# A change to a kernel

A Trainium2 kernel in raw Bass. Each change is traced through the code before it is run; then its result is given, and at the end why.

## The inputs

From the reference program:

~~~python
D_MODEL = 2048
BATCH = 1
SEQ = 256
DEPTH = 1
DEC_BATCH = 8
DEC_SEQ = 8
PAST_LEN = 1024
PAGE_SIZE = 128
HEAD_DIM = 64
RW_WIDTH = D_MODEL // 2
RW_HEADS = RW_WIDTH // HEAD_DIM
AT_WIDTH = D_MODEL - RW_WIDTH
AT_HEADS = AT_WIDTH // HEAD_DIM
MIX_WIDTH = RW_WIDTH + AT_WIDTH
DECAY_LORA = 64
ICLR_LORA = 64
GATE_LORA = 128
GN_EPS = 64e-5
IDX_HEADS = 16
IDX_DIM = 64
TOPK_MAX = 256
Q_BLOCK = 128
N_BUCKETS = 32
MAX_DISTANCE = 128
MEM_TOKENS = 256
X_HEADS = 4
X_HEAD_DIM = 128
X_WIDTH = X_HEADS * X_HEAD_DIM
N_GROUPS = 4
EXPERTS_PER_GROUP = 8
N_EXPERTS = N_GROUPS * EXPERTS_PER_GROUP
TOP_K_EXPERT = 2
D_EXPERT = 512
MOE_BLOCK = 64
NORM_EPS = 1e-6
RW_SPLITS = [RW_WIDTH, 2 * RW_WIDTH, 3 * RW_WIDTH, 3 * RW_WIDTH + DECAY_LORA, 3 * RW_WIDTH + DECAY_LORA + ICLR_LORA]
RW_PROJ = 3 * RW_WIDTH + DECAY_LORA + ICLR_LORA + GATE_LORA
AT_PROJ = 3 * AT_WIDTH + IDX_HEADS * IDX_DIM + IDX_DIM + IDX_HEADS
PROJ_WIDTH = RW_PROJ + AT_PROJ
~~~

The reference program's inputs, by name, type and shape:

~~~text
x_prompt: float32 [1, 256, 2048]
x_sample: float32 [8, 8, 2048]
mem_prompt: float32 [1, 256, 2048]
cache_k: float32 [1, 80, 128, 16, 64]
cache_v: float32 [1, 80, 128, 16, 64]
cache_idx_k: float32 [1, 80, 128, 64]
page_table: int32 [8, 8]
state_wkv: float32 [1, 8, 16, 64, 64]
state_shift: float32 [1, 8, 3328]
cache_mem_k: float32 [1, 8, 256, 4, 128]
cache_mem_v: float32 [1, 8, 256, 4, 128]
g_mix: float32 [1, 2048]
w_in: float32 [1, 2048, 7504]
mu_shift: float32 [1, 3328]
rw_w0: float32 [1, 1024]
rw_w2: float32 [1, 64, 1024]
rw_a0: float32 [1, 1024]
rw_a2: float32 [1, 64, 1024]
rw_g2: float32 [1, 128, 1024]
rw_kk: float32 [1, 1024]
rw_ka: float32 [1, 1024]
rw_rk: float32 [1, 16, 64]
rw_ln_g: float32 [1, 1024]
rw_ln_b: float32 [1, 1024]
w_out: float32 [1, 2048, 2048]
g_cross: float32 [1, 2048]
g_mem: float32 [1, 2048]
w_cq: float32 [1, 2048, 512]
w_ck: float32 [1, 2048, 512]
w_cv: float32 [1, 2048, 512]
w_co: float32 [1, 512, 2048]
g_ffn: float32 [1, 2048]
w_rg: float32 [1, 2048, 4]
b_rg: float32 [1, 4]
w_re: float32 [1, 2048, 32]
b_re: float32 [1, 32]
w_e1: float32 [1, 32, 2048, 512]
w_e3: float32 [1, 32, 2048, 512]
w_e2: float32 [1, 32, 512, 2048]
rel_bias: float32 [32, 16]
g_final: float32 [2048]
~~~

## The kernel

This version passes the check below. Parts that the changes do not touch are left out, as marked.

~~~python
import math
from contextlib import ExitStack
import numpy as np
import concourse.bass as bass
from concourse import mybir
F32 = mybir.dt.float32
I32 = mybir.dt.int32
ALU = mybir.AluOpType
ACT = mybir.ActivationFunctionType
AXX = mybir.AxisListType.X
P = 128
D = 2048
KT = D // P
SP_, SS = 256, 64
TOK = SP_ + SS
DB, T = 8, 8
TILES = [(0, 128), (128, 128), (256, 64)]
HD = 64
NH = 16
HP = NH // 2
RWT = 26
# ... lines 22 to 27 left out
CP, CS = 32, 8
PAST, PAGE, NPG = 1024, 128, 8
KEYS = PAST + SS
NEG = -1.0e30
XW, XH, MEM = 512, 4, 256
NE, NG, EPG, DE = 32, 4, 8, 512
# ... lines 34 to 37 left out
TOPK_P, TOPK_S = 64, 256
# ... lines 39 to 47 left out
def consts():
# ... lines 49 to 78 left out
    cns = np.where((bq[:, None] // T == bq[None, :] // T) & (bq[None, :] % T <= bq[:, None] % T), 0, NEG)
    hq = np.arange(P)
    rep = np.stack([(bq[:, None] // T == b) & (bq[:, None] % T == hq[None, :] % T) for b in range(DB)], 1)
    reph = np.zeros((P, P))
    reph[64:80] = np.arange(NH)[:, None] == hq[None, :] // T
    dqq = hq[:, None] % T == bq[None, :] % T
    at, parts = 0, []
    for n, a in [("cn", cn), ("cns", pad(cns)), ("rep", pad(rep)), ("reph", reph), ("dqq", dqq), ("iota", p[:, None])]:
# ... lines 87 to 98 left out
    dist = np.maximum(PAST + T - 1 - np.arange(REV), 0)
# ... lines 100 to 106 left out
def cdw(cd, n):
    return cd[:, CW[n][0]:CW[n][0] + CW[n][1]]
# ... lines 109 to 112 left out
def build(nc, I, O, C):
    st = ExitStack()
    with st:
        def keep(name, shape, dt=F32):
            return st.enter_context(nc.sbuf_tensor(name, shape, dt))
        sems = Semaphores(nc, st)
        sem, pool_dma_sem = sems.new, sems.of_pool_dma
        bank = [st.enter_context(nc.psum_tensor(f"bank{i}", [P, 512], F32)) for i in range(8)]
# ... lines 121 to 123 left out
        pcol = lambda n: prm[:, PRM[n][0] // P, PRM[n][0] % P:PRM[n][0] % P + PRM[n][1]]
        fr = keep("fr", [P, RWT, TOK])
        x1 = keep("x1", [P, 3, D])
        xf = x1[:, :, :].rearrange("p t d -> p (t d)")
        ph = (nc, pool_dma_sem, sem, bank, cm, cw, pcol, prm, fr, sems.retire)
        rev_d = nc.dram_tensor("rev_d", (NH, REV), F32, kind="Internal").ap()
# ... lines 130 to 147 stand in the diff
                         iqs=view(wf, 10880, DB, HP, 2, T), wts=view(wf, 11904, 576), nm=view(wf, 12480, 2, SP_))
                S["ki"] = fr[:, 13:, :].rearrange("p n c -> p (n c)")[:, 0:DB * NPG * HD].rearrange("p (b n d) -> p b n d", b=DB, n=NPG)
                pj = Projection(sems, bank, wproj, S["ht"], S["fa"], fr, I["w_in"][0].rearrange("(kt p) n -> p kt n", p=P))
                project(ph, I, C, pj, rev_d, tp_d, bs_d, S)
# ... lines 152 to 160 stand in the diff
                R = {"t": [al(f"t{i}", [P, HP, TOK])[:, :, :] for i in range(1, 7)] + [al("ar", [P, 2, HP, TOK])], **A}
                R["al"] = al
                rwkv_prepare(ph, I, O, C, mkv_d, R)
                sems.next_stage()
                rwkv_core(ph, I, O, ao_d, R)
                sems.next_stage()
                rwkv_finish(ph, I, O, C, R)
                sems.next_stage()
            with ExitStack() as tmp:
                al = lambda n, s, d=F32: tmp.enter_context(nc.sbuf_tensor(n, s, d))
                S = {"mk": al("mk", [P, 2, XW]), "mv": al("mv", [P, 2, XW]), "mkt": al("mkt", [P, XH, MEM]), "qt": al("qt", [P, XH, TOK]),
                     "ckk": al("ckk", [P, 4, 2, XW]), **A}
                mix_out(ph, I, O, mkv_d, S)
                sems.next_stage()
                cross(ph, I, O, S)
                sems.next_stage()
        with ExitStack() as tmp:
            al = lambda n, s, d=F32: tmp.enter_context(nc.sbuf_tensor(n, s, d))
            S = {"x1": x1, "hn": al("hn", [P, 3, D]), "cmo": al("cmo", [P, CONSTS["c_moe"].shape[1]]), "c_moe": C["c_moe"],
                 "gates": al("gates", [P, 3, NE]), "slot": al("slot", [P, 3, NE]), "rounds": al("rounds", [P, 1], I32),
                 "gx": al("gx", [P, KT]), "w": al("wexp", [P, RING, 2, 4 * DE]), "s_w": [sems.lasting(f"wexp_in{i}") for i in range(RING)]}
            route(ph, I, S)
            sems.next_stage()
            experts(ph, I, S)
            sems.next_stage()
            finish(ph, I, O, S)
class Semaphores:
# ... lines 188 to 194 left out
    def lasting(self, name):
        return self.kept.enter_context(self.nc.semaphore(name))
# ... lines 197 to 213 left out
def norm_to_features(ph, tag, x, sizes, gain, ht, wait_x, tb, scratch, out=None, by_row=False):
    nc, pool_dma_sem, sem, bank, cm, cw, pcol, prm, fr, retire = ph
# ... lines 216 to 228 left out
    def dve(v):
# ... lines 230 to 240 left out
        for t, m in enumerate(sizes):
            for q in range(KT // 4):
# ... lines 243 to 245 left out
                v.tensor_tensor(ht[:, 4 * q:4 * q + 4, 128 * t:128 * t + m],
                                bank[tb[q % 2]][:, 0:4 * m].rearrange("p (a m) -> p a m", a=4),
                                gain[:, 4 * q:4 * q + 4].unsqueeze(2).to_broadcast([P, 4, m]), ALU.mult).then_inc(tpr, 1)
# ... lines 249 to 264 left out
class Projection:
    def __init__(self, sems, bank, w, ht, fa, fr, win):
        self.bank, self.w, self.ht, self.win = bank, w, ht, win
        self.s_w = [sems.lasting("win0_in"), sems.lasting("win1_in")]
        self.made, self.taken = sems.lasting("f_made"), sems.lasting("f_taken")
# ... lines 270 to 310 left out
def project(ph, I, C, pj, rev_d, tp_d, bs_d, S):
    nc, pool_dma_sem, sem, bank, cm, cw, pcol, prm, fr, retire = ph
    ht, ss, cd, pti, ki, ci = S["ht"], S["ss"], S["cd"], S["pti"], S["ki"], I["cache_idx_k"][0]
# ... lines 314 to 317 left out
        al = lambda n, s, d=F32: tmp.enter_context(nc.sbuf_tensor(n, s, d))
# ... lines 319 to 340 left out
    with nc.Block() as block:
        @block.sync
        def _(sp):
            for t, (t0, m) in enumerate(TILES):
                src = I["x_prompt"][0] if t < 2 else I["x_sample"].rearrange("b t d -> (b t) d")
                sp.dma_start(x[:m, t, :], src[t0 % SP_:t0 % SP_ + m, :]).then_inc(s_x[t], 16)
                if t == 0:
                    sp.dma_start(cm[:, :], C["c_main"]).then_inc(s_c, 16)
# ... lines 349 to 353 left out
            sp.dma_start(bk, C["c_bkt"]).then_inc(s_bk, 16)
            sp.dma_start(rb[:, :], I["rel_bias"]).then_inc(s_bk, 16)
            sp.dma_start(cd[:, :], C["c_dsa"]).then_inc(s_cd, 16)
            sp.dma_start(pti[:, :], I["page_table"].rearrange("b n -> (b n)").unsqueeze(0)).then_inc(s_pt, 16)
            sp.wait_ge(s_pt, 16)
            for c in range(4):
                for i in range(NPG * DB // 4 * c, NPG * DB // 4 * (c + 1)):
                    load_page(sp, I, pti, ki[:, i // NPG, i % NPG, :], ci, i).then_inc(s_ki, 16)
# ... lines 362 to 366 left out
            sp.wait_ge(s_ki, 16 * NPG * DB)
# ... lines 368 to 373 left out
        def _(a):
            load_params(a, by_act, s_prin[1])
            act_n(a)
            for i in range(3):
                pj.take(a, i + 1)
                a.wait_ge(rv_made, i + 1)
                a.activation(rv[:, 512 * i:512 * i + 512], bank[5][:NH, :], ACT.Copy).then_inc(rv_read, 1)
            pj.take(a, K0)
        @block.vector
        def _(v):
# ... lines 384 to 389 left out
            v.tensor_copy(ss[:, :, :], bank[4][:, 0:208].rearrange("p (b c) -> p b c", b=DB)).then_inc(ss_done, 1)
        @block.tensor
        def _(e):
# ... lines 393 to 402 left out
            for i in range(3):
# ... lines 404 to 408 left out
                e.matmul(bank[5][:NH, :], rb[:, :], bk[:, 512 * i:512 * i + 512], start=True, stop=True).then_inc(rv_made, 1)
# ... lines 410 to 416 left out
def load_recurrent_constants(sp, I, C, S):
    wf, s_lora = S["wf"], S["s_lora"]
    sp.dma_start(view(wf, LORA["w2a2"], NH * HD, rows=64), I["rw_w2"][0]).then_inc(s_lora, 16)
    sp.dma_start(wf[64:P, LORA["w2a2"]:LORA["w2a2"] + NH * HD], I["rw_a2"][0]).then_inc(s_lora, 16)
    sp.dma_start(view(wf, LORA["heads"], CONSTS["c_heads"].shape[1]), C["c_heads"]).then_inc(s_lora, 16)
    sp.dma_start(view(wf, MEMX, 2, D), I["mem_prompt"][0].rearrange("(t p) d -> p t d", p=P)).then_inc(S["s_memx"], 16)
    sp.dma_start(view(wf, LORA["g2"], NH * HD), I["rw_g2"][0]).then_inc(s_lora, 16)
def load_memory_weights(sp, I, S, c):
    dst = view((S["wf"], S["xf"])[c % 2], MEMW[c % 2], KT, PCH)
    src = I[("w_ck", "w_cv")[c // 2]][0].rearrange("(kt p) n -> p kt n", p=P)[:, :, PCH * (c % 2):PCH * (c % 2) + PCH]
    sp.dma_start(dst, src).then_inc(S["s_wm"][c % 2], 16)
def rwkv_prepare(ph, I, O, C, mkv_d, R):
    nc, pool_dma_sem, sem, bank, cm, cw, pcol, prm, fr, retire = ph
    t1, t2, t3, t4, t5, t6, ar = R["t"]
    wf, s_lora, s_memx, s_wm = R["wf"], R["s_lora"], R["s_memx"], R["s_wm"]
    with ExitStack() as tmp:
        al = lambda n, s, d=F32: tmp.enter_context(nc.sbuf_tensor(n, s, d))
# ... lines 434 to 452 left out
    with nc.Block() as block:
        @block.sync
        def _(sp):
# ... lines 456 to 459 left out
            for i, n in enumerate(("mk_p", "mv_p")):
                sp.wait_ge(mem_taken, 4 * i + 4)
                sp.dma_start(mkv_d[i], mkv[:, i, :, :]).then_inc(s_mkv, 16)
                for t in range(2):
                    sp.dma_start(O[n][0, 0].rearrange("s h d -> s (h d)")[P * t:P * t + P, :], mkv[:, i, t, :]).then_inc(s_mkv, 16)
            retire(sp)
        @block.vector
        def _(v):
# ... lines 468 to 479 left out
            v.wait_ge(nb_read, HP)
# ... lines 481 to 507 left out
        def _(a):
# ... lines 509 to 527 left out
            a.activation(nr[:, :], bank[4][0:NH, 0:TOK], ACT.Sqrt).then_inc(nr_root, 1)
# ... lines 529 to 554 left out
        def _(e):
            at = [0]
            def memory(count):
                for _ in range(count):
                    g, k = divmod(at[0], KT)
                    c, t = divmod(g, 2)
                    if k == 0:
                        e.wait_ge(s_wm[c % 2], 16 * (c // 2 + 1))
# ... lines 563 to 568 left out
            e.wait_ge(s_memx, 16)
# ... lines 570 to 576 left out
            e.wait_ge(s_lora, 64)
# ... lines 578 to 612 left out
def rwkv_core(ph, I, O, ao_d, R):
    nc, pool_dma_sem, sem, bank, cm, cw, pcol, prm, fr, retire = ph
# ... lines 615 to 618 left out
        al = lambda n, s, d=F32: tmp.enter_context(nc.sbuf_tensor(n, s, d))
# ... lines 620 to 689 left out
    with nc.Block() as block:
        @block.sync
        def _(sp):
# ... lines 693 to 702 left out
            sp.dma_start(fr[:, 8:16, :], ao_d).then_inc(R["s_ao"], 16)
# ... lines 704 to 707 left out
        def _(g):
# ... lines 709 to 719 left out
            for k, f0, gi, hg, ti, t0, m, q, hp in quads():
# ... lines 721 to 733 left out
                for dst, col in ((bx, 1), (vx, 3)):
                    for p_ in range(2):
                        g.tensor_tensor(dst[:, p_, 0:E, :], tm[:, p_, col, :].unsqueeze(1).to_broadcast([P, E, P]), em, ALU.mult).then_inc(bv_spread, 1)
# ... lines 737 to 788 left out
        def _(v):
# ... lines 790 to 794 left out
            def chain(gi, place):
                for part, cg, c in parts(gi, place):
                    hg, ti = GROUPS[cg]
                    t0, _ = TILES[ti]
                    C = CP if ti < 2 else CS
# ... lines 800 to 825 left out
                    v.tensor_tensor(yt[:, 4 * hg:4 * hg + 4, t0 + C * c:t0 + C * (c + 1)],
                                    bank[CHB][:, 0:4 * C].rearrange("p (a t) -> p a t", a=4),
                                    qys[:, buf, 1, :, C * c:C * (c + 1)], ALU.add).then_inc(y_read, 1)
                    n["ready"] += 1
                    v.wait_ge(st_ready, n["ready"])
            for k, f0, gi, hg, ti, t0, m, q, hp in quads():
                two = cw("ab16" if ti < 2 else "ab8").rearrange("s (a t) -> s a t", a=2)
                low = cw("lo16" if ti < 2 else "lo8")
                for i in range(2 if ti == 2 else 0):
                    v.wait_ge(ab_made, 6 * k + 2 * i + 2)
                    v.tensor_tensor((ab, ak)[i][:, :, :, 0:m], bank[2 + 2 * i][:, :].rearrange("s (h a t) -> s h a t", h=4, a=2),
                                    two.unsqueeze(1).to_broadcast([P, 4, 2, m]), ALU.mult).then_inc(ab_read, 2)
                if ti == 2:
                    v.wait_ge(ab_made, 6 * k + 6)
                    v.tensor_tensor(a1[:, :, 0:m], bank[6][:, 0:4 * m].rearrange("s (h t) -> s h t", h=4),
                                    low.unsqueeze(1).to_broadcast([P, 4, m]), ALU.mult).then_inc(ab_read, 2)
                for i in range(4 if ti < 2 else 0):
                    v.wait_ge(ab_made, 6 * k + i + 1)
                    dst = (ab, ak)[i // 2]
                    v.tensor_tensor(dst[:, i % 2::2, :, 0:SS],
                                    bank[2 + i][:, 0:4 * SS].rearrange("s (h a t) -> s h a t", h=2, a=2),
                                    two.unsqueeze(1).to_broadcast([P, 2, 2, SS]), ALU.mult).then_inc(ab_read, 1)
                for i in range(2 if ti < 2 else 0):
                    v.wait_ge(ab_made, 6 * k + 5 + i)
                    v.tensor_tensor(a1[:, i::2, 0:SS], bank[(6, 1)[i]][:, 0:2 * SS].rearrange("s (h t) -> s h t", h=2),
                                    low.unsqueeze(1).to_broadcast([P, 2, SS]), ALU.mult).then_inc(ab_read, 1)
# ... lines 852 to 869 left out
                for h in range(4):
                    v.tensor_tensor(wx[:, h, 0:ne, :], xx[:, h, HD:P].unsqueeze(1).to_broadcast([P, ne, HD]), em, ALU.mult).then_inc(w_spread, 1)
# ... lines 872 to 897 left out
        def _(e):
            n = {"step": 0, "ready": 0, "load": 0, "export": 0}
            half = lambda z, h: z[HD * (h % 2):HD * (h % 2) + HD]
            def chain(gi, place):
                for part, cg, c in parts(gi, place):
                    hg, ti = GROUPS[cg]
                    C = CP if ti < 2 else CS
# ... lines 905 to 943 left out
            for k, f0, gi, hg, ti, t0, m, q, hp in quads():
# ... lines 945 to 1002 left out
                for it in range(nit):
# ... lines 1004 to 1007 left out
                    lo = (lambda h: a1[:, h, 0:SS]) if it == 0 else (lambda h: pw[:, (it - 1) % 2, 1, h, 0:SS])
# ... lines 1009 to 1109 left out
def rwkv_finish(ph, I, O, C, R):
    nc, pool_dma_sem, sem, bank, cm, cw, pcol, prm, fr, retire = ph
# ... lines 1112 to 1120 left out
    with nc.Block() as block:
        @block.sync
        def _(sp):
            sp.dma_start(heads[:, :], C["c_heads"]).then_inc(s_c, 16)
# ... lines 1125 to 1161 left out
        def _(a):
# ... lines 1163 to 1167 left out
            a.activation(nr[:, :], bank[4][0:NH, 0:TOK], ACT.Sqrt, scale=1.0 / HD, bias=epsb[0:NH, 0:1]).then_inc(s_read, 1)
# ... lines 1169 to 1185 left out
def dsa_select(ph, I, O, pj, rev_d, tp_d, bs_d, S):
    nc, pool_dma_sem, sem, bank, cm, cw, pcol, prm, fr, retire = ph
    fa, ik2, vtp, vts, ikw, nm, cd, iqs, wts, ki, nms = [S[n] for n in ("fa", "ik2", "vtp", "vts", "ikw", "nm", "cd", "iqs", "wts", "ki", "nms")]
# ... lines 1189 to 1193 left out
    with ExitStack() as tmp:
        al = lambda n, s, d=F32: tmp.enter_context(nc.sbuf_tensor(n, s, d))
        m8 = al("m8", [P, 8])
        need = al("need", [P, 1])
        cum = al("cum", [P, KEYS])
        one = al("one", [P, 1])
    rl, acc, rln, wsc = view(S["xf"], 4096, 2, SP_), view(S["xf"], 4608, 2, SP_), view(S["xf"], 5120, DB, SS), view(S["xf"], 5872, 2, NH)
    sc, turns = view(S["wf"], 12992, KEYS, rows=SS), view(S["wf"], 14080, 2, KEYS)
# ... lines 1202 to 1215 left out
    with nc.Block() as block:
        @block.sync
        def _(sp):
# ... lines 1219 to 1225 left out
            sp.dma_start(tp_d, bass.AP(rev_d.tensor, PAST + T - 1 - P, [[REV, NH], [-1, P], [1, 3 * P]])).then_inc(s_rv, 16)
            sp.dma_start(bs_d[:, :, 0:PAST], bass.AP(rev_d.tensor, T - 1, [[REV, NH], [-1, T], [1, PAST]])).then_inc(s_rv, 16)
            for b in range(DB):
                sp.dma_start(bs_d[:, :, PAST + T * b:PAST + T * b + T], bass.AP(rev_d.tensor, L, [[REV, NH], [-1, T], [1, T]])).then_inc(s_rv, 16)
# ... lines 1230 to 1241 left out
        def _(g):
            for b in range(DB):
                if b >= 2:
                    g.wait_ge(kit_made, 2 * (b - 1))
                g.tensor_copy(kd[:, b % 2, :, :, :], ki[:, b, :, :].unsqueeze(2).to_broadcast([P, NPG, 2, HD])).then_inc(kd_done, 1)
        @block.tensor
        def _(e):
            for t, (t0, m) in enumerate(TILES):
                e.transpose(bank[t][:m, 0:80], fa[:80, 32, t0:t0 + m], cw("ident")[:80, :80]).then_inc(ikw_made, 1)
            e.matmul(bank[5][:, 0:SS], cdw(cd, "reph")[64:80, :], fa[64:80, 32, SP_:], start=True, stop=True).then_inc(wt_made, 1)
# ... lines 1252 to 1308 left out
        def _(a):
# ... lines 1310 to 1329 left out
            for b in range(DB):
                for i, (c0, c1) in enumerate(cols):
# ... lines 1332 to 1334 left out
                    a.activation(srl[:, c0:c1], bank[2 + i][:, :], ACT.Relu).then_inc(srelu_done, 1)
# ... lines 1336 to 1351 left out
        def _(v):
            d = chain_of(v, dch)
            d(v.memset(one[:, :], 1.0))
# ... lines 1355 to 1357 left out
            d(v.tensor_scalar(wsc[:, :, :], ikw[:, 0:2, HD:HD + NH], IDXW, None, ALU.mult))
# ... lines 1359 to 1364 left out
            for n in range(NH):
                accumulate(n)
            d(v.memset(iqs[:, :, :, :, :], 0.0))
            for p_ in range(2):
                r = slice(HD * p_, HD * p_ + HD)
                ins = v.tensor_copy(iqs[r, :, :, p_, :], fa[r, 24:32, SP_:].rearrange("p h (b q) -> p b h q", q=T))
# ... lines 1371 to 1374 left out
            v.tensor_tensor(wts[:, :].rearrange("p (b x) -> p b x", x=72)[:, :, 0:T], bank[5][:, 0:SS].rearrange("p (b q) -> p b q", q=T),
                            cdw(cd, "dqq").rearrange("p (b q) -> p b q", q=T), ALU.mult).then_inc(wts_ready, 1)
            for n in range(NH, 2 * NH):
                accumulate(n)
            for qt in range(2):
                nk = P * (qt + 1)
                cn = cdw(cd, "cn")[:, SP_ * qt:SP_ * qt + nk]
                scp = acc[:, qt, 0:nk]
                d(v.tensor_tensor(scp, scp, cn, ALU.add))
                for r in range(top_turns(TOPK_P)):
                    top_turn(v, d, r, scp, turns, m8, TOPK_P, nk, P)
                top_mask(v, d, scp, m8, turns[:, 0, 0:nk], turns[:, 1, 0:nk], cum[:, 0:nk], one[:, 0:1].to_broadcast([P, nk]), need, TOPK_P, nm[:, qt, 0:nk], P)
                d(v.tensor_tensor(nm[:, qt, 0:nk], nm[:, qt, 0:nk], cn, ALU.min))
            v.wait_ge(new_made, 1)
            v.scalar_tensor_tensor(sc[:, PAST:], bank[4][:SS, 0:SS], IDXW, cdw(cd, "cns")[0:SS, :], ALU.mult, ALU.add).then_inc(sc_read, 1)
            v.wait_ge(sc_made, DB)
            for i, (c0, c1) in enumerate(cols):
                v.tensor_scalar(sc[:, c0:c1], bank[5 + i][:SS, :], IDXW, None, ALU.mult).then_inc(sc_read, 1)
# ... lines 1393 to 1400 stand in the diff
    src = sc if r == 0 else wk[:rows, (r - 1) % 2, 0:nk]
    d(v.max(m8[:rows, :], src))
    if r < top_turns(topk) - 1:
        d(v.match_replace(wk[:rows, r % 2, 0:nk], m8[:rows, :], src, NEG * 3))
def top_mask(v, d, sc, m8, gt, eq, cum, ones, need, topk, out, rows):
    last = (topk - 1) % 8
    least = m8[:rows, last:last + 1]
    d(v.tensor_scalar(gt, sc, least, None, ALU.is_gt))
    d(v.tensor_scalar(eq, sc, least, None, ALU.is_equal))
    d(v.tensor_reduce(need[:rows, :], gt, AXX, ALU.add))
    d(v.tensor_scalar(need[:rows, :], need[:rows, :], -1.0, float(topk), ALU.mult, ALU.add))
    d(v.tensor_tensor_scan(cum, ones, eq, 0.0, ALU.mult, ALU.add))
    d(v.scalar_tensor_tensor(eq, cum, need[:rows, :], eq, ALU.is_le, ALU.mult))
# ... lines 1414 to 1420 stand in the diff
        al = lambda n, s, d=F32: tmp.enter_context(nc.sbuf_tensor(n, s, d))
        sm = al("sm", [P, 3, 2, 2])
    bp, lg, pt = view(S["wf"], 12992, 2, 2, SP_), view(S["wf"], 14016, 2, 2, SP_), view(S["wf"], 15040, 2, 4, P)
    s_bp = [sem("bias_in0"), sem("bias_in1")]
    bm_done, qk_made, lg_done, mx_done, ex_done, rc_done = [sem("p_" + n) for n in ("bm", "qk", "logits", "max", "exp", "recip")]
    nrm, pt_made, pt_read, o_made, o_read, qkn_done = [sem("p_" + n) for n in ("norm", "turned", "taken", "o", "o_read", "sample_qk_kept")]
    units = [(qt, hp) for qt in range(2) for hp in range(HP)]
    fill = (FILL_PROMPT - FILL_PROMPT0) // len(units) // 2
    def normalize(g, n):
        nk = P * (units[n][0] + 1)
        g.wait_ge(rc_done, n + 1)
        g.tensor_tensor(lg[:, n % 2, :, 0:nk], lg[:, n % 2, :, 0:nk], sm[:, 2, n % 2, :].unsqueeze(2).to_broadcast([P, 2, nk]), ALU.mult).then_inc(nrm, 1)
    def take(a, n):
        qt, hp = units[n]
        a.wait_ge(pt_made, n + 1)
        a.activation(pt[:, n % 2, :, :].rearrange("p (h j) q -> p h j q", h=2)[:, :, 0:qt + 1, :],
                     bank[4][:, :].rearrange("p (h j q) -> p h j q", h=2, j=2)[:, :, 0:qt + 1, :], ACT.Copy).then_inc(pt_read, 1)
        a.wait_ge(o_made, n + 1)
        a.activation(ao[:, hp, P * qt:P * qt + P], bank[6][:, 0:P], ACT.Copy).then_inc(o_read, 1)
# ... lines 1440 to 1445 stand in the diff
                if n >= 2:
                    sp.wait_ge(lg_done, 2 * (n - 1))
                src = tp_d[2 * hp:2 * hp + 2, :, P * (1 - qt):P * (1 - qt) + nk].rearrange("h p s -> p h s")
# ... lines 1449 to 1454 stand in the diff
        @block.gpsimd
        def _(g):
            for n, (qt, hp) in enumerate(units):
                nk = P * (qt + 1)
                g.wait_ge(s_bp[n % 2], 16 * (n // 2 + 1))
                g.tensor_tensor(bp[:, n % 2, :, 0:nk], bp[:, n % 2, :, 0:nk], nm[:, qt, 0:nk].unsqueeze(1).to_broadcast([P, 2, nk]), ALU.add).then_inc(bm_done, 1)
# ... lines 1461 to 1464 left out
        def _(e):
            def qk(n):
                qt, hp = units[n]
                nk = P * (qt + 1)
                if n >= 2:
                    e.wait_ge(lg_done, 2 * (n - 1))
# ... lines 1471 to 1475 left out
            for n, (qt, hp) in enumerate(units):
# ... lines 1477 to 1482 left out
                for p_ in range(2):
                    for j in range(qt + 1):
                        ins = e.transpose(bank[4][:, (2 * p_ + j) * P:(2 * p_ + j + 1) * P], lg[:, n % 2, p_, j * P:(j + 1) * P], cw("ident"))
# ... lines 1486 to 1496 left out
        def _(a):
            for n, (qt, hp) in enumerate(units):
                nk = P * (qt + 1)
                a.wait_ge(mx_done, n + 1)
                for p_ in range(2):
                    a.activation(lg[:, n % 2, p_, 0:nk], lg[:, n % 2, p_, 0:nk], ACT.Exp, bias=sm[:, 0, n % 2, p_:p_ + 1],
# ... lines 1503 to 1509 left out
        def _(v):
            for n, (qt, hp) in enumerate(units):
                nk = P * (qt + 1)
                v.wait_ge(bm_done, n + 1)
                if n >= 2:
                    v.wait_ge(pt_made, n - 1)
                for p_ in range(2):
                    v.wait_ge(qk_made, 2 * n + p_ + 1)
                    v.scalar_tensor_tensor(lg[:, n % 2, p_, 0:nk], bank[2 * (n % 2) + p_][:, 0:nk], HD ** -0.5, bp[:, n % 2, p_, 0:nk],
                                           ALU.mult, ALU.add).then_inc(lg_done, 1)
                v.wait_ge(lg_done, 2 * n + 2)
                v.tensor_reduce(sm[:, 0, n % 2, :], lg[:, n % 2, :, 0:nk], AXX, ALU.max, negate=True).then_inc(mx_done, 1)
                if n == 1:
                    v.tensor_copy(S["qn"][:, :, :], fa[:, 0:8, SP_:]).then_inc(qkn_done, 1)
# ... lines 1524 to 1534 stand in the diff
    with ExitStack() as tmp:
        al = lambda n, s, d=F32: tmp.enter_context(nc.sbuf_tensor(n, s, d))
        qs = al("qs", [P, 1152])
        diff = al("diff", [P, 2, TOK])
        sm = al("ssm", [P, 4])
    wf = S["wf"]
    vp, kp, ktr = view(S["xf"], 0, VPN, AT), view(wf, 0, NPG, AT), view(wf, 8192, HP, 512)
    pt, bs, lg, om = view(wf, 12288, 9, P), view(wf, 13440, KEYS), view(wf, 14528, KEYS), view(wf, 15616, 2 * P)
# ... lines 1543 to 1548 stand in the diff
    s_k = [sem(f"k_pages_in{i}") for i in range(2)]
    s_v = [pool_dma_sem(f"v_pages_in{i}") for i in range(VPN // 2)]
    ck = I["cache_k"][0].rearrange("n p h d -> n p (h d)")
    cv = I["cache_v"][0].rearrange("n p h d -> n p (h d)")
    cols = KEY_COLS[0:2]
    ktr_made, ktr_read, qs_ready, qk_grp, new_made, new_kept = [sem("a_" + n) for n in ("k_turned", "k_taken", "q_spread", "qk_group", "new_logits", "new_kept")]
    lg_done, mx_done, ex_done, rc_done, nrm = [sem("a_" + n) for n in ("logits", "max", "exp", "recip", "norm")]
# ... lines 1556 to 1567 left out
    with nc.Block() as block:
        @block.sync
        def _(sp):
            def keys(b):
                for i in range(2):
                    if b:
                        sp.wait_ge(ktr_made, 16 * (b - 1) + 8 * i + 8)
                    for n in range(4):
                        load_page(sp, I, pti, kp[:, 4 * i + n, :], ck, NPG * b + 4 * i + n).then_inc(s_k[i], 16)
                    if b:
                        pj.load(sp, pj.free_chunks(tiles_by(at_turns(b - 1) + 8 * i + 7)))
            keys(0)
# ... lines 1580 to 1585 stand in the diff
            sp.wait_ge(ktr_made, 16 * DB)
            load_recurrent_constants(sp, I, C, S)
            sp.wait_ge(qk_grp, 4 * DB)
            load_memory_weights(sp, I, S, 0)
            sp.wait_ge(sho_sb, 3)
            sp.dma_start(O["shift_p"][0, 0].rearrange("(c p) -> c p", p=P), shw[0:26, 0, :]).then_inc(s_sho, 16)
            dst = O["shift_s"][0].rearrange("b (c p) -> (b c) p", p=P)
            for g in range(2):
                sp.dma_start(dst[104 * g:104 * g + 104, :], shw[:, 1 + g, :]).then_inc(s_sho, 16)
            sp.wait_ge(o_read, 4 * DB)
            sp.dma_start(ao_d[:, :, SP_:], ao[:, :, :]).then_inc(s_ao, 16)
            retire(sp)
            sp.wait_ge(s_ao, 16)
# ... lines 1599 to 1608 stand in the diff
        def _(e):
            def new_logits(b):
# ... lines 1611 to 1617 stand in the diff
                ins.then_inc(new_made, 1)
# ... lines 1619 to 1633 stand in the diff
                    i, y = divmod(turn, 8)
                    g = 16 * b + turn
                    hp = HPS[y]
                    if y == 0:
                        e.wait_ge(s_k[i], 64 * (b + 1))
                    if g >= 2:
# ... lines 1640 to 1649 left out
            for b in range(DB):
# ... lines 1651 to 1656 left out
                for c in range(3):
                    if 3 * b + c >= 1:
                        e.wait_ge(pt_read, 3 * b + c)
                    for n in range(4 * c, min(4 * c + 4, 9)):
                        w = P if n < 8 else SS
                        ins = e.transpose(bank[5][:w, (n % 4) * P:(n % 4 + 1) * P], lg[:, n * P:n * P + w], cw("ident"))
# ... lines 1663 to 1691 left out
        def _(a):
# ... lines 1693 to 1699 left out
            def exponent(b):
                a.wait_ge(mx_done, b + 1)
                a.activation(lg[:, :], lg[:, :], ACT.Exp, bias=sm[:, 0:1], accum_out=sm[:, 1:2]).then_inc(ex_done, 1)
            take_keys(0)
            exponent(0)
            for b in range(DB):
# ... lines 1706 to 1716 left out
                for p_ in range(2):
                    for c in range(2):
                        r = slice(HD * p_, HD * p_ + HD)
                        a.activation(ao[r, c:8:2, T * b:T * b + T],
                                     bank[7][r, (2 + c) * P:(3 + c) * P].rearrange("p (j x q) -> p j x q", x=4, q=T)[:, :, 2 * c + p_, :], ACT.Copy).then_inc(o_read, 1)
# ... lines 1722 to 1728 left out
        def _(v):
            def spread(b):
                if b:
                    v.wait_ge(qk_grp, 4 * b)
                for p_ in range(2):
                    r = slice(HD * p_, HD * p_ + HD)
                    v.tensor_copy(qs[r, :].rearrange("p (h x) -> p h x", x=144)[:, :, T * p_:T * p_ + T], qn[r, :, T * b:T * b + T]).then_inc(qs_ready, 1)
            def keep_new(b):
                v.wait_ge(new_made, b + 1)
                v.scalar_tensor_tensor(lgn[:, :], bank[5][:, 0:SS], HD ** -0.5, bs[:, PAST:], ALU.mult, ALU.add).then_inc(new_kept, 1)
            d = chain_of(v, shift_ch)
            def shift(g):
                c0, n = 2 * g, 2
                v.wait_ge(pj.taken, ATT + c0 + n)
                v.tensor_copy(sho[:, :, c0:c0 + n], fr[:, c0:c0 + n, SP_ - 1:TOK:8].rearrange("p c i -> p i c")).then_inc(sho_ready, 1)
                f, dd = fr[:, c0:c0 + n, :], diff[:, 0:n, :]
                fs_, ds = f[:, :, SP_:].rearrange("p c (b t) -> p c b t", t=T), dd[:, :, SP_:].rearrange("p c (b t) -> p c b t", t=T)
                v.tensor_tensor(dd[:, :, 1:SP_], f[:, :, 0:SP_ - 1], f[:, :, 1:SP_], ALU.subtract)
                v.tensor_scalar(dd[:, :, 0], f[:, :, 0], -1.0, None, ALU.mult)
                v.tensor_tensor(ds[:, :, :, 1:T], fs_[:, :, :, 0:T - 1], fs_[:, :, :, 1:T], ALU.subtract)
                d(v.tensor_tensor(ds[:, :, :, 0], ss[:, :, c0:c0 + n].rearrange("p b c -> p c b"), fs_[:, :, :, 0], ALU.subtract))
                d(v.tensor_tensor(dd, dd, pcol("mu_shift")[:, c0:c0 + n].unsqueeze(2).to_broadcast([P, n, TOK]), ALU.mult))
                v.wait_ge(sho_ready, g + 1)
                d(v.tensor_tensor(f, f, dd, ALU.add))
            v.memset(qs[:, :], 0.0).then_inc(qs_zero, 1)
            v.wait_ge(qs_zero, 1)
            spread(0)
            v.wait_ge(s_bs, 16)
            keep_new(0)
# ... lines 1758 to 1766 stand in the diff
                v.tensor_copy(lg[:, PAST:], lgn[:, :]).then_inc(lg_done, 1)
                v.wait_ge(lg_done, 3 * b + 3)
                v.tensor_reduce(sm[:, 0:1], lg[:, :], AXX, ALU.max, negate=True).then_inc(mx_done, 1)
                if b + 1 < DB:
                    keep_new(b + 1)
# ... lines 1772 to 1774 left out
                v.tensor_scalar(lg[:, :], lg[:, :], sm[:, 2:3], None, ALU.mult).then_inc(nrm, 1)
                for g in SHIFTS.get(b, ()):
                    shift(g)
def mix_out(ph, I, O, mkv_d, S):
    nc, pool_dma_sem, sem, bank, cm, cw, pcol, prm, fr, retire = ph
    x1, mk, mv, mkt, qt_, ckk = S["x1"], S["mk"], S["mv"], S["mkt"], S["qt"], S["ckk"]
    with ExitStack() as tmp:
        al = lambda n, s, d=F32: tmp.enter_context(nc.sbuf_tensor(n, s, d))
# ... lines 1783 to 1794 left out
    with nc.Block() as block:
# ... lines 1796 to 1826 left out
        def _(v):
            v.memset(eps, EPS).then_inc(n_eps, 1)
            v.wait_ge(S["s_x1"], 48)
            def keep(t):
                m = TILES[t][1]
                for q in range(KT // 4):
                    v.wait_ge(n_turned, 4 * t + q + 1)
                    v.tensor_tensor(ht[:, 4 * q:4 * q + 4, P * t:P * t + m], bank[4 + q % 3][:, 0:4 * m].rearrange("p (a m) -> p a m", a=4),
                                    pcol("g_cross")[:, 4 * q:4 * q + 4].unsqueeze(2).to_broadcast([P, 4, m]), ALU.mult).then_inc(n_kept, 1)
# ... lines 1836 to 1904 left out
def cross(ph, I, O, S):
    nc, pool_dma_sem, sem, bank, cm, cw, pcol, prm, fr, retire = ph
    x1, mk, mv, mkt, qt_, ckk = S["x1"], S["mk"], S["mv"], S["mkt"], S["qt"], S["ckk"]
    cvv, wco = view(S["wf"], 8192, 4, 2, XW), view(S["wf"], 0, XH, D)
    with ExitStack() as tmp:
        al = lambda n, s, d=F32: tmp.enter_context(nc.sbuf_tensor(n, s, d))
# ... lines 1911 to 1913 left out
        lg = al("clg", [P, 4, 4, MEM])
# ... lines 1915 to 1917 left out
    qk_made, lg_done, mx_done, ex_done, rc_done, nrm = [sem("c_" + n) for n in ("qk", "logits", "max", "exp", "recip", "norm")]
# ... lines 1919 to 1927 left out
    with nc.Block() as block:
# ... lines 1929 to 1935 left out
        def _(a):
            for b in range(4):
                a.dma_start(cvv[:, b, :, :], cvd[b]).then_inc(s_v, 16)
            def exponent(n):
                a.wait_ge(mx_done, n + 1)
                for j in range(nh(UN[n])):
                    a.activation(lg[:, n, j, :], lg[:, n, j, :], ACT.Exp, bias=sm[:, n, 0, j:j + 1], accum_out=sm[:, n, 1, j:j + 1]).then_inc(ex_done, 1)
# ... lines 1943 to 1976 left out
        def _(e):
# ... lines 1978 to 1983 left out
            def sample_logits(n):
                e.wait_ge(lg_done, n)
# ... lines 1986 to 2057 left out
        def _(v):
            v.memset(qx[:, :, :], 0.0).then_inc(qx_zero, 1)
            v.wait_ge(qx_zero, 1)
            for b in range(DB):
                v.tensor_copy(qx[:, b, :].rearrange("p (h x) -> p h x", x=40)[:, :, 0:T], qt_[:, :, SP_ + T * b:SP_ + T * b + T]).then_inc(qx_ready, 1)
            def softmax(n):
                u = UN[n]
                if u[0] == "p":
# ... lines 2066 to 2068 left out
                    ins.then_inc(lg_done, 1)
                else:
                    v.wait_ge(qk_made, 4 + 4 * (u[1] + 1))
                    v.tensor_scalar(lg[:, n, 0, :], bank[LGB[n][0]][:, 0:MEM], P ** -0.5, None, ALU.mult).then_inc(lg_done, 1)
                v.wait_ge(lg_done, n + 1)
                w = nh(u)
                v.tensor_reduce(sm[:, n, 0, 0:w], lg[:, n, 0:w, :], AXX, ALU.max, negate=True).then_inc(mx_done, 1)
# ... lines 2076 to 2078 left out
                v.tensor_tensor(lg[:, n, 0:w, :], lg[:, n, 0:w, :], sm[:, n, 2, 0:w].unsqueeze(2).to_broadcast([P, w, MEM]), ALU.mult).then_inc(nrm, 1)
# ... lines 2080 to 2093 left out
def route(ph, I, S):
    nc, pool_dma_sem, sem, bank, cm, cw, pcol, prm, fr, retire = ph
    x1, hn, cmo, gates, slot, rounds = S["x1"], S["hn"], S["cmo"], S["gates"], S["slot"], S["rounds"]
    with ExitStack() as tmp:
        al = lambda n, s, d=F32: tmp.enter_context(nc.sbuf_tensor(n, s, d))
# ... lines 2099 to 2101 left out
        lo = al("rlog", [P, 3, NG + NE])
# ... lines 2103 to 2107 left out
        m8 = al("rm8", [P, 3, 8])
        gt = al("rgt", [P, 3, NE])
        eq = al("req", [P, 3, NE])
        cum = al("rcum", [P, 3, NE])
        ex = al("rex", [P, 3, NE])
        ws = al("rws", [P, 3])
        need = al("rneed", [P, 1])
# ... lines 2115 to 2124 left out
    with nc.Block() as block:
# ... lines 2126 to 2165 left out
        def _(v):
# ... lines 2167 to 2189 left out
            v.tensor_tensor(ex[:, :, :], el, m8[:, :, 0:1].to_broadcast([P, 3, NE]), ALU.subtract).then_inc(subs, 1)
# ... lines 2191 to 2210 left out
def load_expert_unit(sp, I, S, p, u, ahead=0):
# ... lines 2212 to 2229 left out
def experts(ph, I, S):
    nc, pool_dma_sem, sem, bank, cm, cw, pcol, prm, fr, retire = ph
# ... lines 2232 to 2236 left out
        al = lambda n, z: tmp.enter_context(nc.sbuf_tensor(n, z, F32))
# ... lines 2238 to 2254 left out
    with nc.Block() as block:
# ... lines 2256 to 2285 left out
        def _(v):
            mine = lambda z, q: z[:, :, bass.DynSlice(4 * q, 4)].unsqueeze(3).to_broadcast([P, 3, 4, SLOTS])
            cut = lambda z: z.rearrange("p t (e s) -> p t e s", e=4)
            def onehots(r, q):
                v.tensor_tensor(cut(oh), cmw(cmo, "iota_slots").unsqueeze(1).unsqueeze(1).to_broadcast([P, 3, 4, SLOTS]), mine(slot, q), ALU.is_equal).then_inc(oh_ready, 1)
                v.wait_ge(oh_ready, r * QUADS + (q + 1))
            def take_rows(r, q, buf, h):
                for i in range(4):
                    v.wait_ge(xg_made, (r * QUADS + q) * 8 + (4 * h + i + 1))
                    k = first_k(h, i)
                    v.tensor_tensor(xg[buf][:, k:k + 3:2, :], bank[GB[i // 2][i % 2]][:, :].rearrange("p (k s) -> p k s", k=2),
                                    S["gx"][:, k:k + 3:2].unsqueeze(2).to_broadcast([P, 2, QS]), ALU.mult).then_inc(xg_read, 1)
# ... lines 2298 to 2436 left out
def finish(ph, I, O, S):
    nc, pool_dma_sem, sem, bank, cm, cw, pcol, prm, fr, retire = ph
    x1 = S["x1"]
    with ExitStack() as tmp:
        al = lambda n, s, d=F32: tmp.enter_context(nc.sbuf_tensor(n, s, d))
# ... lines 2442 to 2449 left out
    with nc.Block() as block:
        @block.sync
        def _(sp):
# ... lines 2453 to 2455 left out
            for t in range(2):
                sp.wait_ge(fo, t + 1)
                sp.dma_start(O["y_p"][0, P * t:P * t + P, :], x1[:, t, :]).then_inc(s_o, 16)
# ... lines 2459 to 2517 left out
~~~

## The check

Each version is built for the chip and then run in the instruction-level simulator with its race detector on. The run must end, and the outputs must be finite and agree with the reference within bounds. A version can fail by a data race, a semaphore race, a deadlock, NaN or inf, wrong values, a read of memory that it has not written, or a refusal by the build. The simulator fills memory that was never written with NaN and refuses most reads of bytes that still belong to an earlier tile.

## Change 1, to the kernel above

~~~diff
--- before.py
+++ after.py
@@ -130,18 +130,19 @@
         tp_d = nc.dram_tensor("tp_d", (NH, P, 3 * P), F32, kind="Internal").ap()
         bs_d = nc.dram_tensor("bs_d", (NH, T, KEYS), F32, kind="Internal").ap()
         ao_d = nc.dram_tensor("ao_d", (P, HP, TOK), F32, kind="Internal").ap()
+        nm_d = nc.dram_tensor("nm_d", (SS, PAST), F32, kind="Internal").ap()
         mkv_d = nc.dram_tensor("mkv_d", (2, P, 2, XW), F32, kind="Internal").ap()
         with ExitStack() as work_scope:
             work = work_scope.enter_context(nc.sbuf_tensor("work", [P, 16384], F32))
             wf = work[:, :]
             A = {"xf": xf, "wf": wf, "x1": x1, "s_rv": sems.lasting("bias_rows_out"), "s_aop": sems.lasting("prompt_attention_out"),
-                 "s_lora": sems.lasting("lora_in"), "s_memx": sems.lasting("mem_in"), "s_wm": [sems.lasting(f"wmem{i}_in") for i in range(2)],
+                 "s_nm": sems.lasting("sample_mask_out"), "s_bm": sems.lasting("sample_mask_in"), "s_lora": sems.lasting("lora_in"), "s_memx": sems.lasting("mem_in"), "s_wm": [sems.lasting(f"wmem{i}_in") for i in range(2)],
                  "s_wlow": [sems.lasting(f"wmix{i}_low_in") for i in range(2)], "s_whigh": [sems.lasting(f"wmix{i}_high_in") for i in range(2)],
                  "s_x1": sems.lasting("x1_in"), "s_ao": sems.lasting("attention_in"), "s_mkv": sems.lasting("mem_out"), "s_so": [sems.of_pool_dma(f"so_out{i}") for i in range(2)], "s_wco": sems.lasting("wco_in"), "s_ck": [sems.lasting(f"ckk_in{i}") for i in range(4)]}
             with ExitStack() as tmp:
                 al = lambda n, s, d=F32: tmp.enter_context(nc.sbuf_tensor(n, s, d))
                 S = {"vts": al("vts", [SS, AT]), "cd": al("cd", [P, CONSTS["c_dsa"].shape[1]]), "qn": al("qn", [P, HP, SS]), "kn": al("kn", [P, HP, SS]),
-                     "pti": al("pti", [1, DB * NPG], I32), "nms": al("nms", [SS, KEYS]), "aos": al("aos", [P, HP, SS]), "ss": al("ss", [P, DB, RWT]), **A}
+                     "pti": al("pti", [1, DB * NPG], I32), "nms": al("nms", [P, KEYS]), "aos": al("aos", [P, HP, SS]), "ss": al("ss", [P, DB, RWT]), **A}
                 S["ht"] = al("ht", [P, KT, TOK])
                 wproj = al("w", [P, 2, KT, PCH])
                 S.update(vtp=view(xf, 0, 2, AT), aop=view(xf, 2048, HP, SP_), ikw=view(xf, 5632, 3, 80), fa=view(wf, 0, ATT, TOK), ik2=view(wf, 10560, TOK),
@@ -152,9 +153,9 @@
                 sems.next_stage()
                 dsa_select(ph, I, O, pj, rev_d, tp_d, bs_d, S)
                 sems.next_stage()
-                dsa_prompt(ph, I, O, pj, tp_d, ao_d, S)
+                dsa_prompt(ph, I, O, pj, tp_d, ao_d, nm_d, S)
                 sems.next_stage()
-                sample_attention(ph, I, O, C, pj, bs_d, ao_d, S)
+                sample_attention(ph, I, O, C, pj, bs_d, nm_d, ao_d, S)
                 sems.next_stage()
             with ExitStack() as tmp:
                 al = lambda n, s, d=F32: tmp.enter_context(nc.sbuf_tensor(n, s, d))
@@ -1393,8 +1394,8 @@
             v.wait_ge(sc_read, 3)
             for r in range(top_turns(TOPK_S)):
                 top_turn(v, d, r, sc[:, :], turns, m8, TOPK_S, KEYS, SS)
-            top_mask(v, d, sc[:, :], m8, turns[0:SS, 0, :], turns[0:SS, 1, :], cum[0:SS, :], one[0:SS, 0:1].to_broadcast([SS, KEYS]), need, TOPK_S, nms[:, :], SS)
-            d(v.tensor_tensor(nms[:, PAST:], nms[:, PAST:], cdw(cd, "cns")[0:SS, :], ALU.min))
+            top_mask(v, d, sc[:, :], m8, turns[0:SS, 0, :], turns[0:SS, 1, :], cum[0:SS, :], one[0:SS, 0:1].to_broadcast([SS, KEYS]), need, TOPK_S, nms[0:SS, :], SS)
+            d(v.tensor_tensor(nms[0:SS, PAST:], nms[0:SS, PAST:], cdw(cd, "cns")[0:SS, :], ALU.min))
 def top_turns(topk):
     return -(-topk // 8)
 def top_turn(v, d, r, sc, wk, m8, topk, nk, rows):
@@ -1414,7 +1415,7 @@
     d(v.tensor_tensor(gt, gt, eq, ALU.add))
     if out is not None:
         d(v.tensor_scalar(out, gt, -1.0, -NEG, ALU.add, ALU.mult))
-def dsa_prompt(ph, I, O, pj, tp_d, ao_d, S):
+def dsa_prompt(ph, I, O, pj, tp_d, ao_d, nm_d, S):
     nc, pool_dma_sem, sem, bank, cm, cw, pcol, prm, fr, retire = ph
     fa, vt, nm, ao = S["fa"], S["vtp"], S["nm"], S["aop"]
     with ExitStack() as tmp:
@@ -1440,6 +1441,7 @@
     with nc.Block() as block:
         @block.sync
         def _(sp):
+            sp.dma_start(nm_d, S["nms"][0:SS, 0:PAST]).then_inc(S["s_nm"], 16)
             sp.wait_ge(S["s_rv"], 16 * (3 + DB))
             for n, (qt, hp) in enumerate(units):
                 nk = P * (qt + 1)
@@ -1449,6 +1451,8 @@
                 sp.dma_start(bp[:, n % 2, :, 0:nk], src).then_inc(s_bp[n % 2], 16)
                 pj.load(sp, pj.free_chunks(ATT + (FILL_PROMPT0 + 2 * max(0, n - 1) * fill) // KT))
             pj.load(sp, pj.free_chunks(ATT + FILL_PROMPT // KT))
+            sp.wait_ge(S["s_nm"], 16)
+            load_masks(sp, nm_d, S, 0)
             sp.wait_ge(o_read, len(units))
             sp.dma_start(ao_d[:, :, 0:SP_], ao[:, :, :]).then_inc(S["s_aop"], 16)
             retire(sp)
@@ -1524,11 +1528,13 @@
                     v.tensor_copy(S["kn"][:, :, :], fa[:, 8:16, SP_:]).then_inc(qkn_done, 1)
                 v.wait_ge(ex_done, 2 * n + 2)
                 v.reciprocal(sm[:, 2, n % 2, :], sm[:, 1, n % 2, :]).then_inc(rc_done, 1)
+def load_masks(sp, nm_d, S, b):
+    sp.dma_start(S["nms"][:, 0:PAST], bass.AP(nm_d.tensor, PAST * T * b, [[0, NH], [PAST, T], [1, PAST]])).then_inc(S["s_bm"], 16)
 def load_page(sp, I, pti, dst, src, i):
     page = sp.value_load(pti[0:1, i:i + 1], min_val=0, max_val=I["cache_k"].shape[1] - 1)
     return sp.dma_start(dst, src[bass.DynSlice(page, 1), :, :].squeeze(0))
 KEY_COLS = [(0, 512), (512, 1024), (1024, KEYS)]
-def sample_attention(ph, I, O, C, pj, bs_d, ao_d, S):
+def sample_attention(ph, I, O, C, pj, bs_d, nm_d, ao_d, S):
     nc, pool_dma_sem, sem, bank, cm, cw, pcol, prm, fr, retire = ph
     vts, cd, qn, kn, pti, nms, ao, ss = [S[n] for n in ("vts", "cd", "qn", "kn", "pti", "nms", "aos", "ss")]
     VPN = 6
@@ -1543,6 +1549,7 @@
     sho, lgn = view(wf, 15872, 9, RWT), view(wf, 16128, SS)
     shw = cd[0:104, 0:3 * P].rearrange("p (g c) -> p g c", g=3)
     s_bs, s_ao, qs_zero = sem("sample_bias_in"), sem("attention_out"), sem("a_q_zero")
+    bm, s_bm, bm_done = nms[:, 0:PAST], S["s_bm"], sem("a_bias_masked")
     sho_ready, sho_turned, sho_sb, s_sho, shift_ch = [sem(n) for n in (
         "shift_rows_ready", "shift_rows_turned", "shift_rows_copied", "shift_rows_out", "shift_chain")]
     SHG = [(0, 26), (26, 104), (130, 104)]
@@ -1580,6 +1587,9 @@
             sp.dma_start(bs[:, :], bs_d.rearrange("h q s -> (h q) s")).then_inc(s_bs, 16)
             keys(1)
             for b in range(DB):
+                if b + 1 < DB:
+                    sp.wait_ge(lg_done, 3 * b + 3)
+                    load_masks(sp, nm_d, S, b + 1)
                 if b + 2 < DB:
                     keys(b + 2)
                 pj.load(sp, pj.free_chunks(tiles_by(at_p(b) + 3 * FILL_P + FILL_O)))
@@ -1599,10 +1609,19 @@
             sp.wait_ge(s_sho, 48)
         @block.gpsimd
         def _(g):
+            def add_bias(b):
+                if b == 0:
+                    g.wait_ge(s_bs, 16)
+                g.wait_ge(s_bm, 16 * (b + 1))
+                g.tensor_tensor(bm, bm, bs[:, 0:PAST], ALU.add).then_inc(bm_done, 1)
             g.wait_ge(S["s_aop"], 16)
             for m in range(DB * NPG // 2):
                 if m >= VPN // 2:
                     g.wait_ge(o_pair, m - VPN // 2 + 1)
+                if m == 3:
+                    add_bias(0)
+                if m % 4 == 3 and m // 4 + 1 < DB:
+                    add_bias(m // 4 + 1)
                 for n in range(2):
                     load_page(g, I, pti, vp[:, 2 * (m % (VPN // 2)) + n, :], cv, 2 * m + n).then_inc(s_v[m % (VPN // 2)], 16)
         @block.tensor
@@ -1611,7 +1630,7 @@
                 e.wait_ge(qs_ready, 2 * b + 2)
                 if b:
                     e.wait_ge(new_kept, b)
-                e.matmul(bank[5][:, 0:SS], cdw(cd, "rep")[0:SS, P * b:P * b + P], nms[:, PAST:], start=True, stop=False)
+                e.matmul(bank[5][:, 0:SS], cdw(cd, "rep")[0:SS, P * b:P * b + P], nms[0:SS, PAST:], start=True, stop=False)
                 for y, hp in enumerate(HPS):
                     j = 32 * (y % 4)
                     ins = e.matmul(bank[5][j:j + 32, 0:SS], qs[:, hp * P + j:hp * P + j + 32], kn[:, hp, :], start=False, stop=(y >= 4))
@@ -1619,15 +1638,13 @@
             def logits(b):
                 def group(x):
                     i, lo = divmod(x, 2)
-                    if lo == 0:
-                        if b:
-                            e.wait_ge(lg_done, 3 * (b - 1) + i + 1)
-                        e.matmul(bank[2 + i][:, :], cdw(cd, "rep")[0:SS, P * b:P * b + P], nms[:, 512 * i:512 * i + 512], start=True, stop=False)
+                    if lo == 0 and b:
+                        e.wait_ge(lg_done, 3 * (b - 1) + i + 1)
                     e.wait_ge(ktr_read, 16 * b + 4 * x + 4)
                     for y in range(4):
                         hp, j = HPS[4 * lo + y], slice(32 * y, 32 * y + 32)
                         ins = e.matmul(bank[2 + i][j, :], qs[:, hp * P + 32 * y:hp * P + 32 * y + 32], ktr[:, 4 * lo + y, :],
-                                       start=False, stop=(lo == 1))
+                                       start=(lo == 0), stop=(lo == 1))
                     ins.then_inc(qk_grp, 1)
                 new_logits(b)
                 for turn in range(16):
@@ -1758,9 +1775,10 @@
             for b in range(DB):
                 if b:
                     v.wait_ge(pt_made, 3 * b)
+                v.wait_ge(bm_done, b + 1)
                 for i, (c0, c1) in enumerate(cols):
                     v.wait_ge(qk_grp, 4 * b + 2 * i + 2)
-                    v.scalar_tensor_tensor(lg[:, c0:c1], bank[2 + i][:, :], HD ** -0.5, bs[:, c0:c1], ALU.mult, ALU.add).then_inc(lg_done, 1)
+                    v.scalar_tensor_tensor(lg[:, c0:c1], bank[2 + i][:, :], HD ** -0.5, bm[:, c0:c1], ALU.mult, ALU.add).then_inc(lg_done, 1)
                 if b + 1 < DB:
                     spread(b + 1)
                 v.wait_ge(new_kept, b + 1)
~~~

### Trace

**Step 1. The hunks in order.**
- `build`: adds DRAM `nm_d` (64, 1024), lasting semaphores `s_nm` and `s_bm`, and makes `nms` `[P, KEYS]` instead of `[SS, KEYS]`.
- Calls of `dsa_prompt` and `sample_attention` gain `nm_d`.
- `dsa_select`: the final mask writes go to `nms[0:SS, ...]`.
- `dsa_prompt` sync queue: stores `nms[0:SS, 0:PAST]` to `nm_d`, later waits `s_nm` and calls `load_masks(..., 0)`.
- `load_masks`: a broadcast DMA from `nm_d` into `nms[:, 0:PAST]`, incrementing `s_bm`.
- `sample_attention` setup: `bm` is `nms[:, 0:PAST]`; new semaphore `bm_done`.
- Its sync queue: for b = 0..6 waits `lg_done` 3b+3, then loads mask b+1.
- Its gpsimd queue: `add_bias(b)` adds `bs` into `bm`, placed inside the value-page loop.
- Its tensor queue: `new_logits` slices `nms[0:SS, PAST:]`; the mask matmul into banks 2 and 3 goes, and `start` becomes `lo == 0`.
- Its vector queue: waits `bm_done` b+1, and takes `bm` instead of `bs`.

**Step 2. Space and operands.** An SBUF tensor of fewer rows still reserves its bytes on all partitions, so `nms` stays at 1088 × 4 = 4352 bytes per partition. The gpsimd add reads and writes only SBUF fp32, both inputs starting at partition 0, so the ban on PSUM in the Trainium skill (PSUM) is not met. The vector `scalar_tensor_tensor` still has one PSUM input and one SBUF input.

**Step 3. Does the mask land on the right rows?** The source is `[[0, NH], [PAST, T], [1, PAST]]` at `PAST * T * b`. Destination partition 8h+q takes row 8b+q of `nm_d`. For b = 0, partition 9 (h=1, q=1) takes row 1; for b = 7, partition 127 takes row 63, the last. This matches `rep`, which picks bq//T == b and bq%T == hq%T, and `bs_d.rearrange("h q s -> (h q) s")`. The destination is [128, 1024] and the source [16, 8, 1024]: equal element counts, and the step of 0 sits on the source. Whether the builder wants equal shapes is not shown by the printed lines; nothing there says that it refuses.

**Step 4. Values.** The old mask entered PSUM and was scaled by `HD ** -0.5`, giving -1.25e29; now it is -1e30 unscaled. Both vanish in the exponential, and a kept key gets 0 either way. The sums stay finite in fp32.

**Step 5. The round trip in `dsa_prompt`.** `nms` is finished by vector in the stage before. The store increments `s_nm` to 16. `sp.wait_ge(S["s_nm"], 16)` precedes the load that reads `nm_d` and overwrites `nms[:, 0:PAST]`, so both the read of DRAM and the overwrite of SBUF are ordered by a full completion count. Columns `PAST:` are untouched, which leaves the operand of `new_logits` whole. All 128 rows of `bm` get written before any reader that waits `s_bm`.

**Step 6. Could two mask loads share `s_bm` in flight?** Load b+1 is issued after `lg_done` 3b+3, which needs batch b's logits, hence `bm_done` b+1, hence `s_bm` 16(b+1) already consumed. Only one is in flight. The same wait covers the overwrite: the third increment of batch b comes from the copy after both reads of `bm`, and a value of 3b+3 needs all three increments.

**Step 7. PSUM accumulation without the mask matmul.** For group x, i = x//2 and lo = x%2. With lo = 0, four matmuls with `start=True` write partitions 0-31, 32-63, 64-95 and 96-127 of bank 2+i, 512 columns each. Clearing is per bank and quadrant, so none clears another's bits. With lo = 1 the same four slices accumulate with `start=False`. The guard `e.wait_ge(lg_done, 3 * (b - 1) + i + 1)` survives as `if lo == 0 and b`. Sound.

**Step 8. Does the new sync wait stall key loading?** At b = 0 the queue waits `lg_done` 3. That needs the first keys, already issued by `keys(0)`, and `bm_done` 1. At b = 3 it waits 12, needing `keys(3)`, issued at b = 1. Keys are therefore not the obstacle; the question passes to who raises `bm_done`.

**Step 9. The gpsimd loop by hand.** `DB * NPG // 2` is 32 trips and `VPN // 2` is 3.
- m = 0, 1, 2: no wait on `o_pair`, no `add_bias`; value pages 0 to 5 are loaded into the six slots.
- m = 3: `if m >= VPN // 2: g.wait_ge(o_pair, m - VPN // 2 + 1)` comes first, waiting `o_pair` ≥ 1. Only after it comes `if m == 3: add_bias(0)`.
- m = 7 would wait `o_pair` 5, then `add_bias(2)`; m = 27 is the last to add, `add_bias(7)`; m = 31 adds none.

So the first add stands behind the wait for the first release of a value slot.

**Step 10. What must happen before `o_pair` reaches 1?** The wait guards slot `2 * (m % 3)` of `vp`, reused at m = 3 after pair 0 was held there. The increment lies in left-out tensor lines, but its role is fixed by the reuse: pair 0 belongs to batch 0 (pages 0 and 1 of 8), and its consumer is the output product of batch 0. That product needs weights turned from `lg`, shown as `e.transpose(bank[5]..., lg[:, n * P:...], cw("ident"))`, which follow the exponential and normalization.

The exponential waits `mx_done` 1. Vector raises it after `v.wait_ge(lg_done, 3)`. The first two increments of `lg_done` follow the new `v.wait_ge(bm_done, b + 1)`, that is `bm_done` ≥ 1. The only increment of `bm_done` is in `add_bias`.

The circle is: gpsimd waits `o_pair` 1, the output product waits batch 0's softmax, softmax waits `bm_done` 1, and `bm_done` 1 stands behind the gpsimd wait in one in-order queue.

**Step 11. Is there another way out?** An early increment of `o_pair`, before any product, would let page 6 overwrite unread values, so the passing kernel cannot rely on one. No other queue performs `add_bias`. Before this change the vector logits waited only for `s_bs`, set by sync, so the wait at m = 3 was harmless; the new dependency closes the loop. No timing avoids it. The sync queue then also stays at `lg_done` 3.

**Step 12. Weighing.** The new accesses to `nms`, `nm_d` and the banks are ordered as far as the printed lines show. The shape difference in `load_masks` is a minor build doubt. The certain fault is in `sample_attention`, batch 0: `add_bias(0)` sits after the `o_pair` wait that depends on it. The forecast is that the run stops there with gpsimd, vector, tensor, scalar and sync all waiting.

Verdict before the run: it deadlocks (chance of passing: 3 in 100).

### Result

The version deadlocked.

~~~text
DeadlockException: Deadlock detected!
simulate(): machine quiescent with 7 timeline(s) still parked — deadlock:
  Core 0: DVE waits for PL, PL waits for PE, PE waits for DVE.
  The program has branches, so an instruction said to be still to come may never run.
  Core 0: DVE is stuck at I-7722 (EventSemaphore, just before kernel.py:1781): a_bias_masked (Sem192) is 0 and must be >= 1. PL I-4657 (TensorTensor, kernel.py:1616) would add 1, but comes 1 instruction after I-4656, where PL is stuck; 7 more instructions would add to it.
  Core 0: PL is stuck at I-4656 (EventSemaphore, just before kernel.py:1616): a_o_two_pages (Sem216) is 0 and must be >= 1. PE I-5835 (Matmult, kernel.py:1693) would add 1, but comes 139 instructions after I-5670, where PE is stuck; 31 more instructions would add to it.
  Core 0: PE is stuck at I-5670 (EventSemaphore, just before kernel.py:1633): a_q_spread (Sem205) is 2 and must be >= 4. DVE I-7727 (TensorCopy, kernel.py:1752) would add 1, but comes 3 instructions after I-7722, where DVE is stuck; 13 more instructions would add to it.
  Core 0: ACT is stuck at I-7301 (Activation, kernel.py:1719): a_max (Sem210) is 0 and must be >= 1. DVE I-7732 (TensorReduce, kernel.py:1787) would add 1, but comes 6 instructions after I-7722, where DVE is stuck; 7 more instructions would add to it.
  Core 0: SP is stuck at I-3826 (DMACopy, kernel.py:1532): a_logits (Sem209) is 0 and must be >= 3. DVE I-7723 (TensorScalarPtr, kernel.py:1781) would add 1, but comes 1 instruction after I-7722, where DVE is stuck; 23 more instructions would add to it.
~~~

## Trying a fix

Step 10 found this loop: PL at I-4656 awaits a_o_two_pages 1, DVE at I-7722 awaits a_bias_masked 1, PE at I-5670 awaits a_q_spread 4. The repair must put `add_bias(0)` before the `o_pair` wait; directly before it keeps the first six page loads ahead.

~~~diff
--- before.py
+++ after.py
@@ -1617,8 +1617,8 @@
             g.wait_ge(S["s_aop"], 16)
             for m in range(DB * NPG // 2):
+                if m == 3:
+                    add_bias(0)
                 if m >= VPN // 2:
                     g.wait_ge(o_pair, m - VPN // 2 + 1)
-                if m == 3:
-                    add_bias(0)
                 if m % 4 == 3 and m // 4 + 1 < DB:
                     add_bias(m // 4 + 1)
~~~

`add_bias(0)` then needs only `s_bs` and `s_bm` 16, both from sync, so `bm_done` reaches 1 and batch 0 proceeds. Later adds stay behind `o_pair` 4b+1, which likely needs logits of batch b+1 on the tensor queue but not its softmax; mask b+1 needs only `lg_done` 3b+3. No count or space changes. What remains is a race or build-shape fault hidden so far, which the trace gives little reason to expect. Chance of passing: 86 in 100.

The patched version passed the check.

The pass confirms that batch 0 starts and that the check finds no second fault; the patched version was not run on a chip. The patch cures the cycle and gives up nothing of the change. That `o_pair` 4b+1 needs the next batch's logits, but not its softmax, rests on left-out lines. For b = 0 the message supports the first half in part: PE waits for `a_q_spread` 4, the wait of `new_logits(1)`, ahead of the Matmult that raises `o_pair`. The try names the message's loop as step 10's, but step 10 did not have the `a_q_spread` wait. `add_bias(0)` also stands behind gpsimd's wait for `s_aop` 16, which sync raises in the stage before. The load of mask b+1 also stands behind `keys(b + 1)` in the sync queue, for b = 0 too. Its `ktr_made` waits add nothing, since `lg_done` 3b+3 already needs all of batch b's turned keys; the waits inside `pj.load` are in left-out lines.

## Why change 1 failed

The rule comes from the code and the message: a wait in an in-order queue holds every later instruction, here the increment that the wait itself depends on. Before the change, batch 0's logits took `bs` directly and waited on no increment from gpsimd's loop. The Trainium skill on hangs names unsatisfiable semaphore waits as a cause, so a chip would hang too (not run).

The trace in hindsight. Steps 9 and 10 decided it. Step 11 is false in "waited only for `s_bs`, set by sync": the logits loop also waits `qk_grp` at 4b + 2i + 2 and, for b ≥ 1, `pt_made` at 3b. Step 10 placed the `o_pair` increment by inference from left-out lines; the message confirms that a Matmult makes it. Its PE link is incomplete: PE stops earlier, since `spread(1)` sits behind the stuck vector instruction. Step 3's build doubt over `load_masks` is settled for the builder, as the patched version keeps that line.

To carry over. When work that another engine waits for is added to an in-order queue loop, check that no wait ahead of it in the queue, in that trip or an earlier one, depends on that work, directly or through other engines. Follow the first trip on which the old wait takes effect.
